# A change to a kernel

A Trainium2 kernel in Tile. Each change is traced through the code before it is run; then its result is given, and at the end why.

## The inputs

From the reference program:

~~~python
D_MODEL = 1024
BATCH = 1
SEQ = 256
DEPTH = 2
POOL_WINDOWS = (2, 4, 8, 16)
N_POOL_GROUPS = len(POOL_WINDOWS)
POOL_WIDTH = D_MODEL // 2
POOL_GROUP = POOL_WIDTH // N_POOL_GROUPS
RET_HEADS = 4
RET_QK_DIM = 64
RET_V_DIM = 128
RET_WIDTH = RET_HEADS * RET_V_DIM
RET_CHUNK = 128
ROPE_BASE = 10000.0
AB_SPLITS = (POOL_WIDTH,
             POOL_WIDTH + RET_HEADS * RET_QK_DIM,
             POOL_WIDTH + 2 * RET_HEADS * RET_QK_DIM,
             POOL_WIDTH + 2 * RET_HEADS * RET_QK_DIM + RET_WIDTH)
AB_IN = POOL_WIDTH + 2 * RET_HEADS * RET_QK_DIM + 2 * RET_WIDTH
AB_OUT_IN = POOL_WIDTH + RET_WIDTH
HGRN_HEADS = 8
HGRN_EXPAND = 128
HGRN_FDIM = HGRN_HEADS * HGRN_EXPAND
HGRN_V_DIM = D_MODEL // HGRN_HEADS
HGRN_CHUNK = 32
C_SPLITS = (HGRN_FDIM, 2 * HGRN_FDIM, 2 * HGRN_FDIM + D_MODEL)
C_IN = 2 * HGRN_FDIM + 2 * D_MODEL
PEER_HEADS = 8
PEER_NKEYS = 128
PEER_EXPERTS = PEER_NKEYS * PEER_NKEYS
PEER_KEY_DIM = 256
PEER_HALF = PEER_KEY_DIM // 2
def setup_inputs(seed=0):
    out = dict(first_inputs(seed))
    for name, value in second_inputs(seed + 1).items():
        if name != "x":
            out[name + "_2"] = value
    return out
def setup_inputs(seed=0):
    import zlib
    import numpy as np
    out = dict(_drawn_inputs(seed))
    spreads = {}
    factors = {'pool_scale': 3.306, 'ret_norm_g': 3.698, 'hgrn_norm_g': 4.118}
    for name, (base, spread) in spreads.items():
        noise = np.random.default_rng([zlib.crc32(name.encode()), seed]).standard_normal(out[name].shape)
        drawn = base * np.exp(spread * noise) if base else spread * noise
        out[name] = jnp.asarray(drawn.astype(out[name].dtype))
    for name, factor in factors.items():
        out[name] = (out[name] * factor).astype(out[name].dtype)
    return out
~~~

## The kernel

This version passes the check below. Parts that the changes do not touch are left out, as marked.

~~~python
import math
from contextlib import ExitStack
import numpy as np
import concourse.bass as bass
import concourse.tile as tile
from concourse import mybir
from concourse.masks import make_identity
from concourse._compat import with_exitstack
F32 = mybir.dt.float32
F32R = mybir.dt.float32r
F16 = mybir.dt.float16
U32 = mybir.dt.uint32
AF = mybir.ActivationFunctionType
ALU = mybir.AluOpType
AX = mybir.AxisListType.X
P = 128
T = 256
NT = 2
D = 1024
KT = D // P
META = 16
L = META + T
NCHUNK = 64
HEADS = 8
TOPK = 16
ALPHA = 4 ** 0.25
LN_EPS = 1e-5
EPS = 1e-6
LOWEST = -3.0e38
TG = 8
GSCALE = 1024.0
URGENT = 400
POOL_EVERY = 3
TAIL = 3
BG_TOP = 1250
BG_GATE = 1250
class Kern:
    def __init__(self, ctx, tc, a):
        self.tc, self.nc, self.a = tc, tc.nc, a
        pool = lambda name, bufs, **kw: ctx.enter_context(tc.tile_pool(name=name, bufs=bufs, **kw))
        self.const = pool("const", 1)
        self.slots = pool("slots", 4)
        self.ring = pool("ring", 2)
        self.xt = pool("xt", 1)
        self.res = pool("res", 1)
        self.ohp = pool("ohp", 2)
        self.small = pool("small", 2)
        self.dram = pool("dram", 2, space=bass.MemoryType.DRAM)
        self.pacc = pool("pacc", 2, space=bass.MemoryType.PSUM)
        self.pmm = pool("pmm", 4, space=bass.MemoryType.PSUM)
        self.queue = []
        nc = self.nc
        self.ident = self.const.tile([P, P], F32, name="ident")
        make_identity(nc, self.ident)
        self.eps_ln = self.const.tile([P, 1], F32, name="eps_ln")
        nc.vector.memset(self.eps_ln, LN_EPS)
        self.eps_rms = self.const.tile([P, 1], F32, name="eps_rms")
        nc.vector.memset(self.eps_rms, EPS)
    def tables(self):
        nc = self.nc
        self.iota_exp = self.const.tile([P, P, TG], F16, name="iota_exp")
        self.iota16 = self.const.tile([P, TOPK], F32, name="iota16")
        nc.gpsimd.dma_start(out=self.iota16, in_=self.a["c_iota"][0:TOPK].partition_broadcast(P))
        ior = self.small.tile([P, P], F32, name="ior", bufs=1)
        nc.gpsimd.dma_start(out=ior, in_=self.a["c_iota"].partition_broadcast(P))
        nc.gpsimd.tensor_copy(self.iota_exp, ior.unsqueeze(2).to_broadcast([P, P, TG]))
    def mm(self):
        return self.pmm.tile([P, 512], F32, tag="mm", name="mm")
    def acc(self):
        return self.pacc.tile([P, 1024], F32, tag="acc", name="acc")
    def slot(self):
        return Carve(self.slots.tile([P, 8192], F32, tag="slot", name="slot"))
    def xsplit_tiles(self):
        xh = self.xt.tile([P, KT, L], F32R, tag="xh", name="xh")
        xl = self.xt.tile([P, KT, L], F32R, tag="xl", name="xl")
        return xh, xl
    def tick(self):
        for g in list(self.queue):
            if next(g, self) is self:
                self.queue.remove(g)
    def drain(self):
        while self.queue:
            self.tick()
    def paced(self, work, budget):
        credit = 0.0
        while True:
            credit += budget
            with self.tc.issue_after(self.last.ins):
                while credit > 0:
                    c = next(work, self)
                    if c is self:
                        return
                    if not c:
                        credit = 0.0
                        break
                    credit -= c
            yield
    def split(self, hi, lo, src, scale=None):
        nc = self.nc
        if scale is None:
            nc.scalar.copy(hi, src)
            return nc.vector.tensor_sub(lo, src, hi)
        else:
            nc.scalar.activation(hi, src, AF.Copy, scale=scale)
            return nc.vector.scalar_tensor_tensor(lo, src, scale, hi.bitcast(F32), op0=ALU.mult, op1=ALU.subtract)
    def feed(self, plan):
        self.pool_every = 0
        def pieces():
            n = 0
            for dram in plan:
                for c in range(dram.shape[0]):
                    r = self.ring.tile([P, 1024], F32, tag="raw", name="raw", bufs=4)
                    hi = self.ring.tile([P, 1024], F32R, tag="hi", name="hi", bufs=3)
                    lo = self.ring.tile([P, 1024], F32R, tag="lo", name="lo", bufs=3)
                    self.nc.sync.dma_start(out=r, in_=dram[c])
                    n += 1
                    if self.pool_every and n % self.pool_every == 0:
                        self.nc.scalar.copy(hi, r)
                        self.nc.gpsimd.tensor_sub(lo, r, hi)
                    else:
                        self.last = self.split(hi, lo, r)
                    yield hi, lo
        self.pieces = pieces()
        self.ahead = []
        self.look(2)
    def look(self, n, after=None):
        with ExitStack() as st:
            if after is not None:
                st.enter_context(self.tc.issue_after(after.ins))
            while len(self.ahead) < n:
                self.ahead.append(next(self.pieces, None))
    def wsplit(self, k=None):
        self.ahead.append(next(self.pieces, None))
        t = self.ahead.pop(0)
        return t if k is None else tuple(x.rearrange("p (k n) -> p k n", k=k) for x in t)
    def to_dmajor(self, xh, xl, src, off, rows, scale_cols=None):
        nc = self.nc
        n = src.shape[-1] // P
        per = min(512 // rows, n)
        last = None
        for k0 in range(0, n, per):
            ps = self.mm()
            m = min(per, n - k0)
            for i in range(m):
                k = k0 + i
                nc.tensor.transpose(ps[:, i * rows:(i + 1) * rows], src[:, k * P:(k + 1) * P],
                                    self.ident[:rows, :rows])
            if scale_cols is None:
                v = ps[:, :m * rows].rearrange("p (k t) -> p k t", k=m)
                last = self.split(xh[:, k0:k0 + m, off:off + rows], xl[:, k0:k0 + m, off:off + rows], v)
            else:
                for i in range(m):
                    k = k0 + i
                    last = self.split(xh[:, k, off:off + rows], xl[:, k, off:off + rows],
                                      ps[:, i * rows:(i + 1) * rows], scale=scale_cols[:, k:k + 1])
        return last
    def mm3(self, out, lhs, rhs, first, last):
        (ah, al), (bh, bl) = lhs, rhs
        nc = self.nc
        nc.tensor.matmul(out, ah, bh, start=first, stop=False)
        nc.tensor.matmul(out, ah, bl, start=False, stop=False)
        nc.tensor.matmul(out, al, bh, start=False, stop=last)
    def bcast_row(self, out, dram_row):
        self.nc.gpsimd.dma_start(out=out, in_=dram_row.partition_broadcast(P))
    def rstd(self, out, var, eps, scale=1.0):
        nc = self.nc
        nc.scalar.activation(out, var, AF.Sqrt, bias=eps[:out.shape[0]], scale=scale)
        nc.vector.reciprocal(out, out)
    def preload_sqrt(self):
        t = self.small.tile([P, 1], F32, name="warm")
        self.tc.keep_in_program_order(self.nc.scalar.activation(t, self.eps_ln, AF.Sqrt))
    def moments(self, src, rows=P):
        nc = self.nc
        st = self.small.tile([P, 2, 6], F32, name="st")
        for i in range(2):
            nc.vector.bn_stats(out=st[:rows, i], in_=src[:, i * 512:(i + 1) * 512])
        mv = self.small.tile([P, 2], F32, name="mv")
        nc.vector.bn_aggr(out=mv[:rows], in_=st[:rows].rearrange("p a b -> p (a b)"))
        return mv
    def layer_norm(self, h, pre, gb, x=None, then=None):
        nc = self.nc
        last = None
        with self.tc.high_priority(URGENT):
            for tb in range(NT):
                src = h[:, tb]
                st = self.small.tile([P, 2, 6], F32, name="st")
                for i in range(2):
                    e = slice(i * 512, (i + 1) * 512)
                    nc.vector.scalar_tensor_tensor(src[:, e], src[:, e], ALPHA, pre[tb][:, e],
                                                   op0=ALU.mult, op1=ALU.add)
                    nc.vector.bn_stats(out=st[:, i], in_=src[:, e])
                mv = self.small.tile([P, 2], F32, name="mv")
                nc.vector.bn_aggr(out=mv, in_=st.rearrange("p a b -> p (a b)"))
                rs = self.small.tile([P, 1], F32, name="rs")
                self.rstd(rs, mv[:, 1:2], self.eps_ln)
                for i in range(2):
                    e = slice(i * 512, (i + 1) * 512)
                    nc.vector.scalar_tensor_tensor(h[:, tb, e], src[:, e], mv[:, 0:1], gb[:, 0, e],
                                                   op0=ALU.subtract, op1=ALU.mult)
                    nc.vector.scalar_tensor_tensor(h[:, tb, e], h[:, tb, e], rs, gb[:, 1, e],
                                                   op0=ALU.mult, op1=ALU.add)
                    if x:
                        last = self.to_dmajor(x[0][:, 4 * i:], x[1][:, 4 * i:], h[:, tb, e], META + tb * P, P)
                if then:
                    last = then(tb)
        if last:
            self.look(2, last)
    def rms_norm(self, h, row, n, x, tb):
        nc = self.nc
        ss = self.small.tile([P, 2], F32, name="ss2")
        for i in range(2):
            e = slice(i * 512, (i + 1) * 512)
            nc.scalar.activation(n[:, tb, e], h[:, tb, e], AF.Square, accum_out=ss[:, i:i + 1])
        rs = self.small.tile([P, 1], F32, name="rs")
        nc.vector.tensor_add(rs, ss[:, 0:1], ss[:, 1:2])
        self.rstd(rs, rs, self.eps_rms, scale=1.0 / D)
        for i in range(2):
            e = slice(i * 512, (i + 1) * 512)
            nc.vector.scalar_tensor_tensor(n[:, tb, e], h[:, tb, e], rs, row[:, e], op0=ALU.mult, op1=ALU.mult)
            if x:
                last = self.to_dmajor(x[0][:, 4 * i:], x[1][:, 4 * i:], n[:, tb, e], META + tb * P, P)
        return last if x else None
    def rms_scale(self, src, rows=P):
        nc = self.nc
        mv = self.moments(src, rows)
        rs = self.small.tile([P, 1], F32, name="rs")
        nc.vector.scalar_tensor_tensor(rs[:rows], mv[:rows, 0:1], mv[:rows, 0:1], mv[:rows, 1:2],
                                       op0=ALU.mult, op1=ALU.add)
        self.rstd(rs[:rows], rs[:rows], self.eps_rms)
        return rs
    def load_rows(self, w, *rows):
        t = w.take([len(rows), D])
        for i, r in enumerate(rows):
            self.bcast_row(t[:, i], r)
        return t
    def spill(self, h):
        d = self.dram.tile([P, NT, D], F32, tag="h", name="hd")
        self.nc.gpsimd.dma_start(out=d, in_=h)
        return d
    def reload(self, w, d):
        h = w.take([NT, D])
        self.nc.gpsimd.dma_start(out=h, in_=d)
        return h
    def opening(self, groups):
        n = [len(g[1]) for g in groups]
        at = [0] * len(groups)
        for part in range(3):
            for i, (out, terms) in enumerate(groups):
                for a, b, p in terms:
                    if p == part:
                        self.nc.tensor.matmul(out, a, b, start=at[i] == 0, stop=at[i] == n[i] - 1)
                        at[i] += 1
    def first_tok(self, xh, xl):
# ... lines 254 to 256 left out
        for tb in range(NT):
            t = slice(META + tb * P, META + (tb + 1) * P)
            terms = []
            for k in range(KT):
                hi, lo = (w[:, k % 4] for w in ws[k // 4])
                terms += [(xh[:, k, t], hi, 0), (xl[:, k, t], hi, 1), (xh[:, k, t], lo, 2)]
            groups.append((ps[tb], terms))
        self.opening(groups)
        self.tick()
        self.tick()
        return ps
    def first_dm(self, xh, xl, off):
        groups = []
        for _ in range(2):
            hi, lo = self.wsplit(KT)
            terms = []
            for k in range(KT):
                terms += [(hi[:, k], xh[:, k, off:], 0), (hi[:, k], xl[:, k, off:], 1), (lo[:, k], xh[:, k, off:], 2)]
            groups.append((self.mm()[:, :L - off], terms))
        self.opening(groups)
        self.tick()
        self.tick()
        return [g[0] for g in groups]
    def proj_tok(self, xh, xl):
        ps = [self.mm()[:, :256] for _ in range(NT)]
        for kk in range(0, KT, 4):
            hi, lo = self.wsplit(4)
            for tb in range(NT):
                t = slice(META + tb * P, META + (tb + 1) * P)
                for i in range(4):
                    k = kk + i
                    self.mm3(ps[tb], (xh[:, k, t], xl[:, k, t]), (hi[:, i], lo[:, i]), k == 0, k == KT - 1)
            self.tick()
        return ps
    def proj_dm(self, xh, xl, off):
        hi, lo = self.wsplit(KT)
        ps = self.mm()[:, :L - off]
        for k in range(KT):
            self.mm3(ps, (hi[:, k], lo[:, k]), (xh[:, k, off:], xl[:, k, off:]), k == 0, k == KT - 1)
        self.tick()
        return ps
    def out_rows(self, n, y, accs, after=lambda k: None):
        def row(yk, w, tb, m, k):
            t, e = slice(tb * P, (tb + 1) * P), slice(m * 512, (m + 1) * 512)
            self.mm3(accs[tb][:, e], (yk[0][:, t], yk[1][:, t]), (w[0][:, e], w[1][:, e]), k == 0, k == n - 1)
        nxt = y(0)
        for k in range(n - TAIL):
            cur, nxt = nxt, y(k + 1)
            w = self.wsplit()
            for tb in range(NT):
                for m in range(2):
                    row(cur, w, tb, m, k)
            self.tick()
            after(k)
        ys = [nxt] + [y(k) for k in range(n - TAIL + 1, n)]
        self.look(TAIL)
        ws = [self.ahead.pop(0) for _ in range(TAIL)]
        for tb in range(NT):
            for m in range(2):
                for i in range(TAIL):
                    row(ys[i], ws[i], tb, m, n - TAIL + i)
    def peer(self, xh, xl, keys, late):
        nc = self.nc
        sc = self.slot()
        ks = self.slot()
        keysT = ks.take([HEADS, 2, P])
        nc.sync.dma_start(out=keysT, in_=keys)
        qsb = [ks.take([2, T]) for _ in range(2)]
        dec = ks.take([NT, 3, P])
        ku = ks.take([NT, 2, P]).bitcast(U32)
        it = ks.take([NT, HEADS * TOPK]).bitcast(F16).rearrange("p b (h i k) -> p b h i k", h=HEADS, i=2)
        eq = ks.take([NT, P * TOPK // 2]).bitcast(F16).rearrange("p b (s k) -> p b s k", k=TOPK)
        S = sc.take([HEADS, NT, 2, P])
        V = sc.take([NT, HEADS, 2, TOPK])
        I = sc.take([NT, HEADS, 2, TOPK]).bitcast(U32)
        best = sc.take([NT, HEADS, TOPK])
        pos = sc.take([NT, HEADS, TOPK]).bitcast(U32)
        work = sc.take([NT, 2, P])
        cand = sc.take([NT, TOPK, TOPK])
        trs = self.res.tile([P, 4, T], F16, tag="trs", name="trs")
        def top16(vals, idx, src, wk):
            n = 340 if src.shape[-1] > P else 210
            nc.vector.max(out=vals[:, 0:8], in_=src)
            yield n
            nc.vector.max_index(out=idx[:, 0:8], in_max=vals[:, 0:8], in_values=src)
            yield n
            nc.vector.match_replace(out=wk, in_to_replace=vals[:, 0:8], in_values=src, imm_value=LOWEST)
            yield n
            nc.vector.max(out=vals[:, 8:16], in_=wk)
            yield n
            nc.vector.max_index(out=idx[:, 8:16], in_max=vals[:, 8:16], in_values=wk)
            yield n
        def abreast(gens):
            while gens:
                for g in list(gens):
                    c = next(g, self)
                    if c is self:
                        gens.remove(g)
                    else:
                        yield c
        def retrieve(h):
            yield from abreast([top16(V[:, tb, h, p], I[:, tb, h, p], S[:, h, tb, p], work[:, tb, p])
                                for tb in range(NT) for p in range(2)])
            for tb in range(NT):
                nc.vector.tensor_add(cand[:, tb], V[:, tb, h, 0].unsqueeze(2).to_broadcast([P, TOPK, TOPK]),
                                     V[:, tb, h, 1].unsqueeze(1).to_broadcast([P, TOPK, TOPK]))
                yield 340
            yield from abreast([top16(best[:, tb, h], pos[:, tb, h], cand[:, tb].rearrange("p a b -> p (a b)"),
                                      work[:, tb].rearrange("p a b -> p (a b)")) for tb in range(NT)])
        def finish(tb):
            f, kt, eqt, itt = dec[:, tb], ku[:, tb], eq[:, tb], it[:, tb]
            g = f[:, 2].rearrange("p (h k) -> p h k", h=HEADS)
            sm = self.small.tile([P, HEADS, 1], F32, tag="sm", name="sm")
            nc.vector.tensor_sub(g, best[:, tb], best[:, tb, :, 0:1].to_broadcast([P, HEADS, TOPK]))
            nc.scalar.activation(g, g, AF.Exp)
            pf = pos[:, tb].rearrange("p h k -> p (h k)")
# ... lines 373 to 378 left out
            for p in range(2):
                e4 = eqt.rearrange("p (h s) k -> p h s k", h=HEADS)
                for i in range(2):
                    s = slice(i * 64, (i + 1) * 64)
                    nc.vector.tensor_tensor(eqt[:, s], f[:, p, s].unsqueeze(2).to_broadcast([P, 64, TOPK]),
                                            self.iota16.unsqueeze(1).to_broadcast([P, 64, TOPK]), op=ALU.is_equal)
                    yield 1150
                    hs = slice(i * 4, (i + 1) * 4)
                    nc.vector.tensor_tensor(e4[:, hs], e4[:, hs],
                                            itt[:, hs, p].unsqueeze(2).to_broadcast([P, 4, TOPK, TOPK]), op=ALU.mult)
                    yield 600
                    nc.vector.tensor_reduce(out=f[:, p, s].unsqueeze(2), in_=eqt[:, s], axis=AX, op=ALU.add)
                    yield 1150
            nc.vector.tensor_reduce(out=sm, in_=g, axis=AX, op=ALU.add)
            nc.vector.reciprocal(sm, sm)
            nc.vector.tensor_scalar_mul(sm, sm, GSCALE)
            nc.vector.tensor_mul(g, g, sm.to_broadcast([P, HEADS, TOPK]))
            yield 800
            yield 0
# ... lines 398 to 400 left out
            c = slice(tb * P, (tb + 1) * P)
            nc.scalar.copy(trs[:, 0:2, c], ps[:, :256].rearrange("p (i t) -> p i t", i=2))
            gt = ps[:, 256:384]
            nc.vector.tensor_copy(trs[:, 2, c], gt)
            nc.vector.tensor_sub(trs[:, 3, c], gt, trs[:, 2, c])
            yield 500
        ready = []
        def retrieval():
            for h in range(HEADS):
                while len(ready) <= h:
                    yield 0
                yield from retrieve(h)
            yield from abreast([finish(0), finish(1)])
        def similar(h, q):
            qs = qsb[h % 2]
            for i in range(2):
                nc.scalar.copy(qs[:, i], q[i])
            yield
            s = self.mm().rearrange("p (t i n) -> p t i n", t=NT, i=2)
            for tb in range(NT):
                for p in range(2):
                    nc.tensor.matmul(s[:, tb, p], qs[:, p, tb * P:(tb + 1) * P], keysT[:, h, p], start=True, stop=True)
            nc.scalar.copy(S[:, h], s)
            ready.append(h)
        def product():
            ps = self.mm().rearrange("p (i t) -> p i t", i=2)
            for i in range(2):
                hi, lo = self.wsplit(KT)
                for k in range(KT):
                    self.mm3(ps[:, i], (hi[:, k], lo[:, k]), (xh[:, k, META:], xl[:, k, META:]), k == 0, k == KT - 1)
                self.tick()
            return ps
        self.queue.append(self.paced(retrieval(), BG_TOP))
        for h in range(HEADS):
            if h == 0:
                q = self.first_dm(xh, xl, META)
            else:
                q = product()
                q = [q[:, 0], q[:, 1]]
            self.queue.append(similar(h, q))
        act = [None] * 4
        half = NCHUNK // 2
        def scores(c):
            q, j = divmod(2 * c, 32)
            if j == 0:
                act[q] = self.slot().take([32, T])
            ps = product()
            nc.scalar.activation(act[q][:, j:j + 2], ps, AF.Gelu)
        def onehots(hf, tg):
            ts = slice(tg * TG, (tg + 1) * TG)
            oh2 = self.ohp.tile([P, P, TG], F16, tag="oh2", name="oh2")
            oh1 = self.ohp.tile([P, 64, TG], F16, tag="oh1", name="oh1", bufs=1)
            nc.vector.tensor_tensor(oh1, self.iota_exp[:, hf * 64:(hf + 1) * 64],
                                    trs[:, 0, ts].unsqueeze(1).to_broadcast([P, 64, TG]), op=ALU.is_equal)
            nc.vector.tensor_tensor(oh2, self.iota_exp, trs[:, 1, ts].unsqueeze(1).to_broadcast([P, P, TG]),
                                    op=ALU.is_equal)
            gs = []
            for i in range(2):
                g = self.ohp.tile([P, 64, TG], F16, tag=f"g{i}", name="g")
                nc.vector.tensor_tensor(g, oh1, trs[:, 2 + i, ts].unsqueeze(1).to_broadcast([P, 64, TG]), op=ALU.mult)
                gs.append(g)
            return ts, oh2, gs
        def apply(hf, ts, oh2, gs):
            G = self.mm().rearrange("p (t j) -> p t j", t=TG)
            for t in range(TG):
                for i in range(2):
                    nc.tensor.matmul(G[:, t], oh2[:, :, t], gs[i][:, :, t], start=i == 0, stop=i == 1)
            for q in range(2):
                v = act[2 * hf + q][:, :, ts].rearrange("p j t -> p t j")
                nc.vector.scalar_tensor_tensor(v, G[:, :, q * 32:(q + 1) * 32], 1.0 / GSCALE, v,
                                               op0=ALU.mult, op1=ALU.mult)
        def gates(hf):
            last = None
            for tg in range(T // TG + 1):
                cur = onehots(hf, tg) if tg < T // TG else None
                yield 1700
                if last:
                    apply(hf, *last)
                    yield 700
                last = cur
        def coef(e):
            q, j = divmod(e, 32)
            ch = self.ring.tile([P, T], F32R, tag="ch", name="ch", bufs=3)
            cl = self.ring.tile([P, T], F32R, tag="cl", name="cl", bufs=3)
            self.split(ch, cl, act[q][:, j])
            return ch, cl
        for c in range(half):
            scores(c)
        self.drain()
        self.queue.append(self.paced(gates(0), BG_GATE))
        for c in range(half, NCHUNK):
            scores(c)
        self.drain()
        self.queue.append(self.paced(gates(1), BG_GATE))
        accs = [self.acc() for _ in range(NT)]
        def after(e):
            if e == NCHUNK - 3:
                self.drain()
            if e == 40:
                self.queue.append(late(accs))
            if e == 2 * NCHUNK - 8:
                self.preload_sqrt()
        self.out_rows(2 * NCHUNK, coef, accs, after)
        return accs
    def mixer_ab(self, xh, xl):
        nc, a = self.nc, self.a
        A, B, Y = self.slot(), self.slot(), self.slot()
# ... lines 508 to 524 left out
        def rotate(dst, ps, tb):
            hv = lambda t: t.rearrange("p (h e i) -> p h e i", h=4, e=2)
            t = tmp[:, tb]
            for e in range(2):
                nc.vector.tensor_mul(hv(t)[:, :, e], hv(ps)[:, :, 1 - e],
                                     rot[:, 1, tb, e * 32:(e + 1) * 32].unsqueeze(1).to_broadcast([P, 4, 32]))
            d = dst.rearrange("p (h i) -> p h i", h=4)
            nc.vector.tensor_mul(d, ps.rearrange("p (h i) -> p h i", h=4),
                                 rot[:, 0, tb].unsqueeze(1).to_broadcast([P, 4, 64]))
            nc.vector.tensor_add(dst, dst, t)
        def retention():
# ... lines 536 to 559 left out
            for tb in range(NT):
                o = oa[:, tb * 512:(tb + 1) * 512]
                for h in range(4):
                    e = slice(h * P, (h + 1) * P)
                    if tb == 0:
                        nc.tensor.matmul(o[:, e], sc[:, h, :P], v[:, 0, e], start=True, stop=True)
                    else:
                        nc.tensor.matmul(o[:, e], sc[:, h, P:T], v[:, 0, e], start=True, stop=False)
                        nc.tensor.matmul(o[:, e], sc[:, h, T:], v[:, 1, e], start=False, stop=True)
                yield
                st = self.small.tile([P, 4, 6], F32, name="hst")
                mv = self.small.tile([P, 4, 2], F32, name="hmv")
                rs = self.small.tile([P, 4, 1], F32, name="hrs")
# ... lines 573 to 577 left out
                for h in range(4):
                    e = slice(h * P, (h + 1) * P)
                    nc.vector.tensor_scalar(yb[:, tb, e], o[:, e], mv[:, h, 0:1], rs[:, h],
                                            op0=ALU.subtract, op1=ALU.mult)
        def pooling():
            while len(done) < 6:
# ... lines 584 to 615 left out
        for tb in range(NT):
            nc.vector.tensor_mul(yb[:, tb], yb[:, tb], sg[:, tb])
        def after(k):
            if k == 0:
                for tb in range(NT):
                    self.to_dmajor(yt[:, 0, 4:], yt[:, 1, 4:], yb[:, tb], tb * P, P, scale_cols=col[:, 4:])
                self.preload_sqrt()
        self.out_rows(KT, lambda k: (yt[:, 0, k], yt[:, 1, k]), accs, after)
        return accs
    def lower_bounds(self, lo_b):
        nc = self.nc
        c = self.small.tile([P, 4, KT], F32, name="lbc", bufs=1)
# ... lines 628 to 644 left out
        d = self.dram.tile([2, D], F32, tag="lb", name="lb")
# ... lines 646 to 648 left out
    def mixer_c(self, xh, xl, lo_b, w):
        nc, a = self.nc, self.a
        A, C, S = self.slot(), self.slot(), self.slot()
# ... lines 652 to 672 left out
        stt = self.small.tile([P, NT, HEADS, 6], F32, name="cst", bufs=1)
        mv = self.small.tile([P, NT, HEADS, 2], F32, name="cmv", bufs=1)
        ss = self.small.tile([P, NT, HEADS, 1], F32, name="css", bufs=1)
# ... lines 676 to 747 left out
        def state_lane(odd):
            for hd in range(odd, HEADS, 2):
                while got["i"] <= hd // 2 or got.get("k", 0) <= 2 * (hd // 4) + 1:
                    yield
                yield from states(hd)
                yield
                got["s", odd] = hd + 1
        def attend_lane(odd):
            for hd in range(odd, HEADS, 2):
                while got["q"] <= hd or got.get(("s", hd % 2), 0) <= hd or got.get("k", 0) <= hd // 2:
                    yield
                yield from attend(hd)
        self.queue += [decays(), state_lane(0), state_lane(1), attend_lane(0), attend_lane(1)]
        for c in range(4):
            ps = self.proj_tok(xh, xl) if c else self.first_tok(xh, xl)
            n = slice(c * 256, (c + 1) * 256)
            for tb in range(NT):
# ... lines 765 to 767 left out
                nc.vector.tensor_add(ft, ft, lo_b[:, 0, n])
                nc.vector.tensor_scalar(ktok[:, tb, n], ft, -1.0, 1.0, op0=ALU.mult, op1=ALU.add)
            got["f"] += 1
        for c in range(4):
# ... lines 772 to 791 left out
        def y(hd):
            e = slice(hd * P, (hd + 1) * P)
            ps = self.mm()[:, :T]
            for tb in range(NT):
                nc.vector.scalar_tensor_tensor(sg[:, tb, e], os[tb][:, e], ss[:, tb, hd], sg[:, tb, e],
                                               op0=ALU.mult, op1=ALU.mult)
                nc.tensor.transpose(ps[:, tb * P:(tb + 1) * P], sg[:, tb, e], self.ident)
            self.split(yh[:, hd, META:], yl[:, hd, META:], ps, scale=col[:, hd:hd + 1])
# ... lines 800 to 804 left out
    def mixer_ssd(self, xh, xl):
        nc, a = self.nc, self.a
        H, G, W = 24, 4, 384
        A, B, C, E = self.slot(), self.slot(), self.slot(), self.slot()
# ... lines 809 to 820 left out
        cw = C.take([20, 5])
        sw = C.take([4, 3])
        col = C.take([12])
        cvr = [E.take([L]) for _ in range(2)]
        xst = [E.take([L]) for _ in range(2)]
        am = E.take([2, 6, P])
        Mt = E.take([2, 6, P])
        cbm = E.take([2, P])
        yo = E.take([2, W])
        row = E.take([3, H])
        dtm = E.take([3, H])
        av = E.take([3, H])
        ea = E.take([NT, H])
        ds = E.take([2, H])
        tot = E.take([H])
        sp = E.take([4, 3 * H])
        ones = E.take([P])
        wdt = E.take([KT, H])
        wdt2 = [self.ring.tile([P, T], F32R, tag=t, name=t, bufs=3)[:, :KT * H].rearrange("p (k n) -> p k n", k=KT)
                for t in ("ch", "cl")]
        scx = E.take([4, L])
        dtd = E.take([L])
        for t, n in ((tri, "c_tri"), (cw, "conv_w"), (sw, "conv_sc"), (col, "ssd_col"), (wdt, "w_dt")):
            nc.scalar.dma_start(out=t, in_=a[n])
        for i, n in enumerate(("dt_bias_2", "a_log_2", "d_skip_2")):
            self.bcast_row(row[:, i], a[n][0])
        nc.gpsimd.memset(ones, 1.0)
        nc.gpsimd.memset(sp, 0.0)
        le, gt = tri[:, 0], tri[:, 1]
        sl = [slice(0, META), slice(META, META + P), slice(META + P, L)]
        rows = [META, P, P]
        got = {"x": 0, "dt": 0, "z": 0, "u0": 0, "u1": 0, "s": 0}
        def steps():
            self.split(*wdt2, wdt)
            yield
            yield
            ps = self.mm()[:H, :L]
            for k in range(KT):
                self.mm3(ps, (wdt2[0][:, k], wdt2[1][:, k]), (xh[:, k], xl[:, k]), k == 0, k == KT - 1)
            nc.scalar.copy(dtd[:H], ps)
            yield
# ... lines 862 to 864 left out
            for b in range(3):
                nc.vector.tensor_add(sp[:rows[b], 0, b * H:(b + 1) * H], ps[:rows[b], b * H:(b + 1) * H], row[:rows[b], 0])
            yield
            x_, e_, z_, w_ = (sp[:, i] for i in range(4))
            nc.vector.tensor_single_scalar(e_, x_, -1.0, op=ALU.mult)
            nc.vector.tensor_tensor(e_, e_, x_, op=ALU.min)
            nc.scalar.activation(e_, e_, AF.Exp)
            nc.scalar.activation(row[:, 1], row[:, 1], AF.Exp)
            yield
            nc.vector.tensor_single_scalar(z_, e_, 2.0, op=ALU.add)
            nc.vector.reciprocal(z_, z_)
            nc.vector.tensor_mul(z_, z_, e_)
            nc.vector.tensor_mul(w_, z_, z_)
            nc.vector.tensor_scalar(e_, w_, 1.0 / 17, 1.0 / 15, op0=ALU.mult, op1=ALU.add)
            yield
            for d in (13, 11, 9, 7, 5, 3, 1):
# ... lines 881 to 886 left out
            dtf = dtm.rearrange("p b h -> p (b h)")
            nc.vector.scalar_tensor_tensor(dtf, e_, 2.0, x_, op0=ALU.mult, op1=ALU.add)
            nc.vector.scalar_tensor_tensor(av, dtm, -1.0, row[:, 1].unsqueeze(1).to_broadcast([P, 3, H]),
                                           op0=ALU.mult, op1=ALU.mult)
            yield
            ps = self.mm()
# ... lines 893 to 902 left out
        def heads(t):
            return t.rearrange("p (h i) -> p h i", i=64)
        def per_head(t, n):
            return t.unsqueeze(2).to_broadcast([t.shape[0], n, 64])
        def turn(m, x):
            yield
# ... lines 909 to 913 left out
            if m < 4:
                e = slice(m * P, (m + 1) * P)
                nc.scalar.copy(Bt[:, 1:, e], ptv)
                nc.scalar.copy(Bt[:META, 0, e], pt[:META, T:T + P])
            else:
                e = slice((m - 8) * P, (m - 7) * P)
                nc.scalar.copy(xs[:, :, e], ptv)
                nc.scalar.copy(xsm[:META, e], pt[:META, T:T + P])
                got["x"] += 1
        def prepare(g):
# ... lines 924 to 927 left out
            for tb in range(NT):
                nc.gpsimd.tensor_mul(heads(y[:, tb, e]), heads(xs[:, tb, e]), per_head(row[:, 2, hs], 6))
            yield
            for tb in range(NT):
# ... lines 932 to 971 left out
        def prepare_lane():
            for g in range(G):
                while got["x"] < 3 * (g + 1) or not got["dt"]:
                    yield
                yield from prepare(g)
        def lane(tb):
            for g in range(G):
                while got["s"] <= g:
                    yield
                yield from unit(g, tb)
                got[f"u{tb}"] = g + 1
        rs = self.small.tile([P, NT, G, 1], F32, name="grs", bufs=1)
        mv = self.small.tile([P, NT, G, 2], F32, name="gmv", bufs=1)
        st = self.small.tile([P, NT, G, 6], F32, name="gst", bufs=1)
# ... lines 986 to 1040 left out
        for tb in range(NT):
# ... lines 1042 to 1044 left out
        def after(k):
            if k == 0:
                for tb in range(NT):
                    self.to_dmajor(yt[:, 0], yt[:, 1], y[:, tb, D:], tb * P, P, scale_cols=col[:, 8:])
                for j in range(4):
                    self.split(yt[:, 0, 4 + j], yt[:, 1, 4 + j], scx[:, j, META:])
                self.preload_sqrt()
        self.out_rows(2 * KT, lambda k: (yh[:, k, META:], yl[:, k, META:]) if k < KT else (yt[:, 0, k - KT], yt[:, 1, k - KT]),
                      accs, after)
        return accs
class Carve:
    def __init__(self, t):
        self.t, self.at = t, 0
    def take(self, shape):
        n = math.prod(shape)
        assert self.at + n <= 8192, (self.at, n)
        v = self.t[:, self.at:self.at + n]
        self.at += n
        if len(shape) == 1:
            return v
        names = "abcd"[:len(shape)]
        pat = f"p ({' '.join(names)}) -> p {' '.join(names)}"
        return v.rearrange(pat, **dict(zip(names, shape)))
def cols_k(w):
    n = w.shape[1] // P
    return np.ascontiguousarray(w.reshape(KT, P, n, P).transpose(2, 1, 0, 3)).reshape(n, P, D)
def halves_k(w):
    n = w.shape[1] // 256
    return np.ascontiguousarray(w.reshape(2, 4, P, n, 256).transpose(3, 0, 2, 1, 4)).reshape(2 * n, P, D)
def rows_k(w):
    return np.ascontiguousarray(w).reshape(-1, P, D)
def keys_t(k):
    return np.ascontiguousarray(k.transpose(3, 0, 1, 2))
def shape_constants():
# ... lines 1079 to 1081 left out
    inv = f32(1.0) / (f32(10000.0) ** np.linspace(0.0, 1.0, 32, dtype=f32))
    ang = t.astype(f32)[:, None] * inv[None, :].astype(f32)
    cos, sin = np.cos(ang).astype(f32), np.sin(ang).astype(f32)
    rot = np.stack([np.concatenate([cos, cos], 1), np.concatenate([-sin, sin], 1)])
    lg = np.log1p(-np.exp2(-5.0 - np.arange(4.0)))
    diff = t[None, :] - i[:, None]
    dec = np.where(diff[:, None] >= 0, 0.125 * np.exp(lg[None, :, None] * np.maximum(diff[:, None], 0)), 0.0)
    band = []
    for w in (2, 4, 8, 16):
        s, u = t[:, None], t[None, :]
        m = np.where((u >= s) & (u - s < w), 1.0 / np.minimum(u + 1, w), 0.0) - (u == s)
        band.append(np.concatenate([m[:P], m[P:, P:]], axis=1))
    same = i[:, None] // 32 == i[None, :] // 32
    le, gt = i[:, None] <= i[None, :], i[:, None] > i[None, :]
    return {
        "c_iota": i.astype(f32),
# ... lines 1098 to 1101 left out
        "c_bgt": (same & gt).astype(f32),
        "c_cm": (i[:, None] // 32 == np.arange(4)[None, :]).astype(f32),
        "c_tri": np.stack([le, gt], axis=1).astype(f32),
    }
def columns(x):
    return np.ascontiguousarray(x.reshape(-1, P).T)
def layouts(i):
# ... lines 1109 to 1116 left out
    order = cat([np.arange(1536, 2560), np.arange(1536)])
    cw = cat([cw, cb[None]])[:, order]
    out = dict(shape_constants())
    out.update(
# ... lines 1121 to 1123 left out
        ab_col=columns(cat([i["pool_scale"][0], i["ret_norm_g"][0]])),
        ab_out=rows_k(i["ab_w_out"][0]),
        c_fi=halves_k(c[:, 1024:3072]),
        c_q=cols_k(c[:, :1024]),
        c_g=halves_k(c[:, 3072:]),
        hgrn_lb=i["hgrn_lb"],
        c_col=columns(i["hgrn_norm_g"][0]),
        c_out=rows_k(i["c_w_out"][0]),
        ln_g=i["ln_g"], ln_b=i["ln_b"],
        meta=i["meta_tokens_2"],
        g_mix_2=i["g_mix_2"], g_ffn_2=i["g_ffn_2"],
        ssd_in=cols_k(cat([xbc[:, order], scc, scx, scb], axis=1)),
        ssd_z=halves_k(z),
        w_dt=np.ascontiguousarray(dt.reshape(KT, P, 24).transpose(1, 0, 2)),
        conv_w=np.ascontiguousarray(cw.reshape(5, 20, P).transpose(2, 1, 0)),
        conv_sc=np.ascontiguousarray(i["conv_sc_w_2"][0].reshape(3, 4, P).transpose(2, 1, 0)),
        dt_bias_2=i["dt_bias_2"], a_log_2=i["a_log_2"], d_skip_2=i["d_skip_2"],
        ssd_col=columns(i["ssd_norm_w_2"][0]),
        ssd_out=rows_k(i["w_out_2"][0]),
        g_final_2=i["g_final_2"],
    )
    tabs = [(i["peer_w_q"][l], i["peer_sub_keys"][l], i["peer_u"][l], i["peer_v"][l]) for l in range(2)]
    tabs.append((i["w_q_2"][0], i["sub_keys_2"][0], i["expert_u_2"][0], i["expert_v_2"][0]))
    for l, (wq, keys, u, v) in enumerate(tabs):
        out[f"wq{l}"], out[f"keys{l}"] = cols_k(wq), keys_t(keys)
        out[f"ut{l}"], out[f"vt{l}"] = cols_k(u.T), rows_k(v)
    return out
PLAN = ("ab_in ab_out wq0 ut0 vt0 c_fi c_q c_g c_out wq1 ut1 vt1 ssd_in ssd_z ssd_out wq2 ut2 vt2").split()
@with_exitstack
def build(ctx, tc, a, out):
    nc = tc.nc
    K = Kern(ctx, tc, a)
    w = K.slot()
    h = w.take([NT, D])
    for tb in range(NT):
        for i in range(2):
            e = slice(i * 512, (i + 1) * 512)
            nc.sync.dma_start(out=h[:, tb, e], in_=a["x"][tb * P:(tb + 1) * P, e])
    x = K.xsplit_tiles()
    for tb in range(NT):
        K.to_dmajor(*x, h[:, tb], META + tb * P, P)
    K.feed([a[n] for n in PLAN])
    K.tables()
    gb = K.load_rows(w, a["ln_g"][0, 0], a["ln_b"][0, 0])
    pre = K.mixer_ab(*x)
    x = K.xsplit_tiles()
    K.layer_norm(h, pre, gb, x)
    hd = K.spill(h)
    kept = {}
    def before_c(accs):
        w = kept["w"] = K.slot()
        kept["gb"] = K.load_rows(w, a["ln_g"][0, 1], a["ln_b"][0, 1])
        kept["lb"] = w.take([2, D])
        kept["h"] = K.reload(w, hd)
        yield from K.lower_bounds(kept["lb"])
    pre = K.peer(*x, a["keys0"], before_c)
    w, h = kept["w"], kept["h"]
    x = K.xsplit_tiles()
    K.layer_norm(h, pre, kept["gb"], x)
    pre = K.mixer_c(*x, kept["lb"], w)
# ... lines 1184 to 1189 left out
    def before_ssd(accs):
        w = kept["w"] = K.slot()
        kept["gb"] = K.load_rows(w, a["ln_g"][1, 1], a["ln_b"][1, 1])
        row = kept["row"] = K.load_rows(w, a["g_mix_2"][0])
        mt = kept["n"] = w.take([NT, D])
        mt = mt[:, 0]
# ... lines 1196 to 1200 left out
        rs = K.rms_scale(mt[:META], META)
        nc.vector.scalar_tensor_tensor(mt[:META], mt[:META], rs[:META], row[:META, 0], op0=ALU.mult, op1=ALU.mult)
        yield
        ps = K.mm()
# ... lines 1205 to 1207 left out
    pre = K.peer(*x, a["keys1"], before_ssd)
    h = kept["h"]
    x = K.xsplit_tiles()
    K.split(x[0][:, :, :META], x[1][:, :, :META], kept["mT"])
    n = kept["n"]
    K.layer_norm(h, pre, kept["gb"], then=lambda tb: K.rms_norm(h, kept["row"][:, 0], n, x, tb))
    hd = K.spill(h)
    pre = K.mixer_ssd(*x)
    w = K.slot()
    row = K.load_rows(w, a["g_ffn_2"][0])
    h = K.reload(w, hd)
    n = w.take([NT, D])
    x = K.xsplit_tiles()
    with tc.high_priority(URGENT):
        for tb in range(NT):
            for i in range(2):
                e = slice(i * 512, (i + 1) * 512)
                nc.vector.tensor_add(h[:, tb, e], h[:, tb, e], pre[tb][:, e])
            last = K.rms_norm(h, row[:, 0], n, x, tb)
    K.look(2, last)
    hd = K.spill(h)
    def before_end(accs):
        w = kept["w"] = K.slot()
        kept["row"] = K.load_rows(w, a["g_final_2"])
        kept["h"] = K.reload(w, hd)
        yield
    pre = K.peer(*x, a["keys2"], before_end)
    h, row = kept["h"], kept["row"]
    n = kept["w"].take([NT, D])
    for tb in range(NT):
        for i in range(2):
            e = slice(i * 512, (i + 1) * 512)
            nc.vector.tensor_add(h[:, tb, e], h[:, tb, e], pre[tb][:, e])
        K.rms_norm(h, row[:, 0], n, None, tb)
        for i in range(2):
            e = slice(i * 512, (i + 1) * 512)
            nc.sync.dma_start(out=out[tb * P:(tb + 1) * P, e], in_=n[:, tb, e])
def kernel(**inputs):
    import concourse.bacc as bacc
    from concourse.bass_utils import run_bass_kernel_spmd
    nc = bacc.Bacc("TRN2", target_bir_lowering=False, num_devices=1)
    arrays = layouts(inputs)
    a = {k: nc.dram_tensor(k, v.shape, mybir.dt.from_np(v.dtype), kind="ExternalInput").ap()
         for k, v in arrays.items()}
    out = nc.dram_tensor("out", (T, D), F32, kind="ExternalOutput").ap()
    with tile.TileContext(nc) as tc:
        build(tc, a, out)
    r = run_bass_kernel_spmd(nc, [arrays], core_ids=[0])
    return np.asarray(r.results[0]["out"]).reshape(1, T, D)
~~~

## The check

Each version is built for the chip and then run in the instruction-level simulator with its race detector on. The run must end, and the outputs must be finite and agree with the reference within bounds. A version can fail by a data race, a semaphore race, a deadlock, NaN or inf, wrong values, a read of memory that it has not written, or a refusal by the build. The simulator fills memory that was never written with NaN and refuses most reads of bytes that still belong to an earlier tile. Tile gives a tile its slot at its first write; tiles of one tag take their slots in the order in which the code first writes them, while other ready work may be reordered; a deadlock over slots is found when the kernel is built.

## Change 1, to the kernel above

~~~diff
--- before.py
+++ after.py
@@ -31,7 +31,7 @@
 GSCALE = 1024.0
 URGENT = 400
 POOL_EVERY = 3
-TAIL = 3
+TAIL = 4
 BG_TOP = 1250
 BG_GATE = 1250
 class Kern:
@@ -107,11 +107,17 @@
         self.pool_every = 0
         def pieces():
             n = 0
-            for dram in plan:
+            for dram, ends in plan:
                 for c in range(dram.shape[0]):
                     r = self.ring.tile([P, 1024], F32, tag="raw", name="raw", bufs=4)
-                    hi = self.ring.tile([P, 1024], F32R, tag="hi", name="hi", bufs=3)
-                    lo = self.ring.tile([P, 1024], F32R, tag="lo", name="lo", bufs=3)
+                    i = c - (dram.shape[0] - TAIL)
+                    if ends and i >= 0:
+                        if i == 0:
+                            tail = self.slot().take([TAIL, 2, 1024]).bitcast(F32R)
+                        hi, lo = tail[:, i, 0], tail[:, i, 1]
+                    else:
+                        hi = self.ring.tile([P, 1024], F32R, tag="hi", name="hi", bufs=3)
+                        lo = self.ring.tile([P, 1024], F32R, tag="lo", name="lo", bufs=3)
                     self.nc.sync.dma_start(out=r, in_=dram[c])
                     n += 1
                     if self.pool_every and n % self.pool_every == 0:
@@ -130,7 +136,7 @@
             while len(self.ahead) < n:
                 self.ahead.append(next(self.pieces, None))
     def wsplit(self, k=None):
-        self.ahead.append(next(self.pieces, None))
+        self.look(3)
         t = self.ahead.pop(0)
         return t if k is None else tuple(x.rearrange("p (k n) -> p k n", k=k) for x in t)
     def to_dmajor(self, xh, xl, src, off, rows, scale_cols=None):
@@ -203,8 +209,6 @@
                         last = self.to_dmajor(x[0][:, 4 * i:], x[1][:, 4 * i:], h[:, tb, e], META + tb * P, P)
                 if then:
                     last = then(tb)
-        if last:
-            self.look(2, last)
     def rms_norm(self, h, row, n, x, tb):
         nc = self.nc
         ss = self.small.tile([P, 2], F32, name="ss2")
@@ -309,7 +313,7 @@
             self.tick()
             after(k)
         ys = [nxt] + [y(k) for k in range(n - TAIL + 1, n)]
-        self.look(TAIL)
+        self.look(TAIL + 3)
         ws = [self.ahead.pop(0) for _ in range(TAIL)]
         for tb in range(NT):
             for m in range(2):
@@ -317,8 +321,8 @@
                     row(ys[i], ws[i], tb, m, n - TAIL + i)
     def peer(self, xh, xl, keys, late):
         nc = self.nc
+        ks = self.slot()
         sc = self.slot()
-        ks = self.slot()
         keysT = ks.take([HEADS, 2, P])
         nc.sync.dma_start(out=keysT, in_=keys)
         qsb = [ks.take([2, T]) for _ in range(2)]
@@ -449,16 +453,15 @@
         def onehots(hf, tg):
             ts = slice(tg * TG, (tg + 1) * TG)
             oh2 = self.ohp.tile([P, P, TG], F16, tag="oh2", name="oh2")
-            oh1 = self.ohp.tile([P, 64, TG], F16, tag="oh1", name="oh1", bufs=1)
+            gs = [self.ohp.tile([P, 64, TG], F16, tag=f"g{i}", name="g") for i in range(2)]
+            oh1 = gs[0]
             nc.vector.tensor_tensor(oh1, self.iota_exp[:, hf * 64:(hf + 1) * 64],
                                     trs[:, 0, ts].unsqueeze(1).to_broadcast([P, 64, TG]), op=ALU.is_equal)
             nc.vector.tensor_tensor(oh2, self.iota_exp, trs[:, 1, ts].unsqueeze(1).to_broadcast([P, P, TG]),
                                     op=ALU.is_equal)
-            gs = []
-            for i in range(2):
-                g = self.ohp.tile([P, 64, TG], F16, tag=f"g{i}", name="g")
-                nc.vector.tensor_tensor(g, oh1, trs[:, 2 + i, ts].unsqueeze(1).to_broadcast([P, 64, TG]), op=ALU.mult)
-                gs.append(g)
+            for i in (1, 0):
+                nc.vector.tensor_tensor(gs[i], oh1, trs[:, 2 + i, ts].unsqueeze(1).to_broadcast([P, 64, TG]),
+                                        op=ALU.mult)
             return ts, oh2, gs
         def apply(hf, ts, oh2, gs):
             G = self.mm().rearrange("p (t j) -> p t j", t=TG)
@@ -480,8 +483,8 @@
                 last = cur
         def coef(e):
             q, j = divmod(e, 32)
-            ch = self.ring.tile([P, T], F32R, tag="ch", name="ch", bufs=3)
-            cl = self.ring.tile([P, T], F32R, tag="cl", name="cl", bufs=3)
+            ch = self.ring.tile([P, T], F32R, tag="ch", name="ch", bufs=4)
+            cl = self.ring.tile([P, T], F32R, tag="cl", name="cl", bufs=4)
             self.split(ch, cl, act[q][:, j])
             return ch, cl
         for c in range(half):
@@ -836,7 +839,7 @@
         sp = E.take([4, 3 * H])
         ones = E.take([P])
         wdt = E.take([KT, H])
-        wdt2 = [self.ring.tile([P, T], F32R, tag=t, name=t, bufs=3)[:, :KT * H].rearrange("p (k n) -> p k n", k=KT)
+        wdt2 = [self.ring.tile([P, T], F32R, tag=t, name=t, bufs=4)[:, :KT * H].rearrange("p (k n) -> p k n", k=KT)
                 for t in ("ch", "cl")]
         scx = E.take([4, L])
         dtd = E.take([L])
@@ -1149,6 +1152,7 @@
         out[f"ut{l}"], out[f"vt{l}"] = cols_k(u.T), rows_k(v)
     return out
 PLAN = ("ab_in ab_out wq0 ut0 vt0 c_fi c_q c_g c_out wq1 ut1 vt1 ssd_in ssd_z ssd_out wq2 ut2 vt2").split()
+ENDS = ("ab_out", "vt0", "c_out", "vt1", "ssd_out", "vt2")
 @with_exitstack
 def build(ctx, tc, a, out):
     nc = tc.nc
@@ -1162,7 +1166,7 @@
     x = K.xsplit_tiles()
     for tb in range(NT):
         K.to_dmajor(*x, h[:, tb], META + tb * P, P)
-    K.feed([a[n] for n in PLAN])
+    K.feed([(a[n], n in ENDS) for n in PLAN])
     K.tables()
     gb = K.load_rows(w, a["ln_g"][0, 0], a["ln_b"][0, 0])
     pre = K.mixer_ab(*x)
@@ -1223,8 +1227,7 @@
             for i in range(2):
                 e = slice(i * 512, (i + 1) * 512)
                 nc.vector.tensor_add(h[:, tb, e], h[:, tb, e], pre[tb][:, e])
-            last = K.rms_norm(h, row[:, 0], n, x, tb)
-    K.look(2, last)
+            K.rms_norm(h, row[:, 0], n, x, tb)
     hd = K.spill(h)
     def before_end(accs):
         w = kept["w"] = K.slot()
~~~

### Trace

**Step 1. The hunks.**
- `TAIL` goes from 3 to 4; it sets the end of `out_rows` and the new `tail` shape.
- `feed`: for tensors in `ENDS`, the last four pieces live in one `slot` tile, `take([TAIL, 2, 1024]).bitcast(F32R)`, instead of ring `hi`/`lo`.
- `wsplit` calls `self.look(3)`, not one append.
- `layer_norm` and `build` lose `look(2, last)`.
- `out_rows` calls `look(TAIL + 3)`.
- `peer` swaps the two `slot()` calls.
- `onehots` drops `oh1`; `gs[0]` serves, multiplied in place, order (1, 0).
- `ch`/`cl` get 4 bufs, also at `wdt2`.
- `ENDS` and pairs in `K.feed`.

**Step 2. Do shape and index agree in `feed`?** 4·2·1024 = 8192 elements, so `assert self.at + n <= 8192` holds exactly. `ab_out` and `c_out` have 8 rows (tail at c = 4..7), `ssd_out` 16 (12..15), `vt*` 128 (124..127). At i = 0 `tail` is bound before its use at i = 1..3. `tail[:, i, 0]` is [128, 1024], the shape of a ring `hi`. F32R and F32 are both 4 bytes, and `split` writes both halves before any matmul reads them. Closed.

**Step 3. Does the piece order survive?** At the start `look(2)` holds pieces 0, 1. The first `wsplit` makes piece 2 and pops 0; two stay. Trip k of `out_rows` generates piece k+2 and pops k. For n = 8 the loop runs k = 0..3; trip 2 makes piece 4 (tail slot opened), trip 3 makes 5. After it `ahead` = [4, 5]; `look(7)` adds 6, 7 and three pieces of the next tensor; four pops take 4..7, leaving three. The following `first_dm` or `first_tok` pops one of three without generating, then generates one. The old path held two and generated two, so four pieces had been made by the second pop in both. For `vt2` the extra entries are `None` and are never popped.

**Step 4. Can ring `hi`/`lo` with 3 bufs hold this?** The three prefetched pieces take the buffers of rows n-7..n-5, whose matmuls need nothing from the prefetched pieces. In `first_dm` the fourth piece waits for the first one's matmuls, which read only the first two pieces. No cycle.

**Step 5. `ys` and `ch`/`cl`.** `[nxt] + [y(k) for k in range(n - 3, n)]` is y(n-4)..y(n-1), four values. Each `coef` takes one `ch` and one `cl`; with four bufs, coefs 124..127 are all live and 124 reuses the buffer of 120, finished long before. The last loop visits i = 0..3 with k = n-4..n-1, so stop falls on k = n-1 and start stays at k = 0. The `after` conditions 40, 61, 120 and 0 all lie below the new loop ends 124, 12 and 4.

**Step 6. Can the fifth claimant on `slots` (4 bufs) deadlock in `peer`?** In `out_rows`, `act[0..3]` hold all four. `late` starts on the tick of k = 41 and takes `act[0]`'s slot, whose last reader is coef 31. The tail's first write is piece 124, made at k = 122; `act[1]` ended with coef 63 and `act[2]` with coef 95. Both gates were drained at e = 61. Tail follows `late` in code, so it takes its slot after `late` has, and `late` does not await the tail. Closed for `vt0..2`.

**Step 7. `mixer_ab`.** Holders are `w` and A, B, Y: full. Piece 4 of `ab_out` appears at k = 2, after `after(0)`, whose `to_dmajor` is the last printed reader of `yb` and `col`. Only `yt` is read later, and `h`, `gb` in `w`. One `take` lies in one slot, so at least one of A, B, Y is dead, and its readers do not need the tail. The allocation lines are left out, but this holds wherever they put `yt`.

**Step 8. `mixer_c`.** At entry `w` is held and `vt0`'s tail dies with its last matmuls, freeing room for A, C, S. At piece 4 (k = 2), could all three still be live? What remains is `sg`, `ss`, `col` for `y(hd)` and `yh`/`yl`. If lines 800 to 804 call `y` lazily, later heads still read `sg`; those instructions need PSUM `mm` and inputs already written, not the tail. Ready work may pass a waiting split, so `sg`'s slot also frees. Where `yh`/`yl` lie is left out; they can pin one slot each at most, and three are available. Not seen to cycle.

**Step 9. `mixer_ssd`.** A, B, C, E use all four; `ssd_out`'s tail opens with piece 12 at k = 10. By then `after(0)` has read `y`, `col` and `scx` for the last time. Slots without `yt` or `yh` are free. The next `K.slot()` comes after the tail in code and finds others dead.

**Step 10. Do the paced NoSync edges add a cycle?** `issue_after(self.last.ins)` could queue vector work behind a split waiting for a slot. Tail splits occur at pieces 124..127, and the drain at 61 has emptied the paced gates; the mixers queue plain generators. Retrieval runs over ring pieces only, and those wait for matmuls of earlier projections.

**Step 11. `onehots` in place.** `gs[0]` receives the comparison. i = 1 reads it and writes `gs[1]`; then i = 0 multiplies `gs[0]` onto itself at identical addresses. Reversed, `gs[1]` would be wrong; the order `(1, 0)` prevents it. All on VectorE; the Trainium skill says its back-to-back read-after-write needs a semaphore, which Tile emits. Two bufs per tag cover `cur` and `last`.

**Step 12. Removed `look(2, last)` and the slot swap.** `last` is unused afterwards; the only ordering lost delayed splits for speed. `ks` is first written by the `keysT` DMA before `S`, the same first-write order as before.

**Step 13. SBUF bytes per partition.** slots 131072; raw 16384; hi, lo 24576; ch, cl 8192; xh, xl 17408; trs 2048; oh2 4096; g0, g1 4096: 207872. const about 2688: 210560. Printed `small` tiles, padded to 32 bytes, 2272: 212832. The Trainium skill's usable figure is about 208 KiB, so next to nothing is left. The change is +2048 for ch/cl and -1024 for `oh1`. Tiles on left-out lines cannot be counted; the total is tight, yet nothing printed exceeds it.

**Step 14. Weighing.** No wrong index, stale operand or slot cycle is found. The riskiest new access is the tail's write into a further `slot` tile; in `mixer_ab` and `mixer_ssd` it is closed by `after(0)` ending the other carves' readers, in `peer` by coef 63 ending `act[1]`. The remaining doubts are the thin SBUF margin and the left-out carves. The forecast is a pass.

Verdict before the run: it passes the check (chance of passing: 80 in 100).

### Result

The version passed the check.

## Why change 1 passed

A near version deadlocked:

~~~text
DeadlockException: Deadlock detected!
Tile ch_10367 (needed by I-10369, InstTensorCopy from kernel.py::101) is waiting for a slot of tag 'ch' (without tag= or offset=, a tile's tag is its name) of pool 'ring' (bufs=3); all of that tag's slots are held by ch_10339, ch_10359, ch_10363.
Tile hi_10519 (needed by I-10522, InstTensorCopy from kernel.py::101) is waiting for a slot of tag 'hi' (without tag= or offset=, a tile's tag is its name) of pool 'ring' (bufs=3); all of that tag's slots are held by hi_10380, hi_10386, hi_10392.
[cut]
~~~

From that version to this one:

~~~diff
--- before.py
+++ after.py
@@ -454,14 +454,13 @@
             ts = slice(tg * TG, (tg + 1) * TG)
             oh2 = self.ohp.tile([P, P, TG], F16, tag="oh2", name="oh2")
-            oh1 = self.ohp.tile([P, 64, TG], F16, tag="oh1", name="oh1", bufs=1)
+            gs = [self.ohp.tile([P, 64, TG], F16, tag=f"g{i}", name="g") for i in range(2)]
+            oh1 = gs[0]
             nc.vector.tensor_tensor(oh1, self.iota_exp[:, hf * 64:(hf + 1) * 64],
                                     trs[:, 0, ts].unsqueeze(1).to_broadcast([P, 64, TG]), op=ALU.is_equal)
             nc.vector.tensor_tensor(oh2, self.iota_exp, trs[:, 1, ts].unsqueeze(1).to_broadcast([P, P, TG]),
                                     op=ALU.is_equal)
-            gs = []
-            for i in range(2):
-                g = self.ohp.tile([P, 64, TG], F16, tag=f"g{i}", name="g")
-                nc.vector.tensor_tensor(g, oh1, trs[:, 2 + i, ts].unsqueeze(1).to_broadcast([P, 64, TG]), op=ALU.mult)
-                gs.append(g)
+            for i in (1, 0):
+                nc.vector.tensor_tensor(gs[i], oh1, trs[:, 2 + i, ts].unsqueeze(1).to_broadcast([P, 64, TG]),
+                                        op=ALU.mult)
             return ts, oh2, gs
         def apply(hf, ts, oh2, gs):
@@ -485,6 +484,6 @@
         def coef(e):
             q, j = divmod(e, 32)
-            ch = self.ring.tile([P, T], F32R, tag="ch", name="ch", bufs=3)
-            cl = self.ring.tile([P, T], F32R, tag="cl", name="cl", bufs=3)
+            ch = self.ring.tile([P, T], F32R, tag="ch", name="ch", bufs=4)
+            cl = self.ring.tile([P, T], F32R, tag="cl", name="cl", bufs=4)
             self.split(ch, cl, act[q][:, j])
             return ch, cl
@@ -841,5 +840,5 @@
         ones = E.take([P])
         wdt = E.take([KT, H])
-        wdt2 = [self.ring.tile([P, T], F32R, tag=t, name=t, bufs=3)[:, :KT * H].rearrange("p (k n) -> p k n", k=KT)
+        wdt2 = [self.ring.tile([P, T], F32R, tag=t, name=t, bufs=4)[:, :KT * H].rearrange("p (k n) -> p k n", k=KT)
                 for t in ("ch", "cl")]
         scx = E.take([4, L])
~~~

The riskiest place is the end of `out_rows`. `ys = [nxt] + [y(k) for k in range(n - TAIL + 1, n)]` makes four values, and the closing loops run `tb`, then `m`, then `i`. `ys[0]` is therefore read again in the last `tb`, `m` pass, after `ys[3]` has been read in the first. In `peer`, `y` is `coef`, so four `ch` and four `cl` tiles must be live together. `tag="ch", name="ch", bufs=4` and its `cl` twin give exactly that. Coef 124 reuses the slot of 120, and coef 127 that of 123; those rows precede the closing loops.

The near version kept `bufs=3`. Its message has `ch_10367` waiting while `ch_10339`, `ch_10359` and `ch_10363` hold every slot: coefs 127 and 124 to 126. Each `coef` call makes two tiles and two instructions, so the step of 4 between the last three numbers marks calls with no matmul between them, which is the list in `ys`. The holders are released only after matmuls queued behind the first read of the fourth value, so the cycle is closed. The wait of `hi_10519` likely follows: `look(TAIL + 3)` filled the three `hi` slots with next pieces, whose matmuls stand behind the same blocked loop.

The rule, that values live together need as many slots, comes from the code's loop order and the message. The kernel before the change was protected by `TAIL = 3` against three slots. The deadlock arose in the build, so nothing reached a chip.

The trace in hindsight. The forecast was right. Step 5 decided it: four coefs "all live", four buffers, 124 on the buffer of 120. It did not spell out that the `tb`, `m`, `i` nesting keeps all four live to the end.

Step 6 is false in "Both gates were drained at e = 61": `gates(0)` was drained by the `self.drain()` before `gates(1)` was queued, so only `gates(1)` could remain at 61. Its conclusion stands.

Steps 7, 8 and 9 rested partly on left-out lines; the pass settles for the build that the tail's slot makes no cycle there. It also settles that the left-out tiles of step 13 do not exceed what the build allows; the printed sum, 212832, recounts correctly.

To carry over. When a loop's tail is lengthened so that several values are computed before a nest whose inner loop revisits them all, count the tiles of every tag that stay live to the last pass and compare the count with that tag's `bufs`.
